# A change to a kernel

A Trainium2 kernel in Tile. Each change is traced through the code before it is run; then its result is given, and at the end why.

## The inputs

From the reference program:

~~~python
D_MODEL = 1024
BATCH = 1
SEQ = 512
DEPTH = 2
GRID_W = 64
CTX_LEN = 256
N_EVEN = (DEPTH + 1) // 2
N_ODD = DEPTH // 2
HEAD_DIM = 64
ATT_HEADS = D_MODEL // (2 * HEAD_DIM)
KV_HEADS = ATT_HEADS // 4
Q_DIM = ATT_HEADS * HEAD_DIM
KV_DIM = KV_HEADS * HEAD_DIM
ATT_COLS = Q_DIM + 2 * KV_DIM
WINDOW = 128
BLOCK = 128
SPAN = BLOCK + 2 * WINDOW
AXIS_DIM = HEAD_DIM // 2
ROPE_BASE = 10000.0
RWKV_N = 64
RWKV_HEADS = D_MODEL // (2 * RWKV_N)
RWKV_DIM = RWKV_HEADS * RWKV_N
DECAY_LORA = 64
ICLR_LORA = 64
GATE_LORA = 128
RWKV_COLS = 3 * RWKV_DIM + DECAY_LORA + ICLR_LORA + GATE_LORA
RWKV_SPLITS = [RWKV_DIM, 2 * RWKV_DIM, 3 * RWKV_DIM,
               3 * RWKV_DIM + DECAY_LORA, 3 * RWKV_DIM + DECAY_LORA + ICLR_LORA]
IN_COLS = ATT_COLS + RWKV_COLS
FOURIER_GROUPS = 4
D_FF = 4 * D_MODEL
N_MOD = 6
NORM_EPS = 1e-6
GN_EPS = 64e-5
NEG_INF = -1e30
kernel_name = "hybrid_swa_rwkv7_fnet_dit"
_drawn_inputs = setup_inputs
def setup_inputs(seed: int = 0) -> dict:
    key = jax.random.key(seed)
    ks = iter(jax.random.split(key, 40))
    nrm = lambda shape, s: jax.random.normal(next(ks), shape, jnp.float32) * s
    uni = lambda shape: jax.random.uniform(next(ks), shape, jnp.float32, 0.0, 0.6)
    D = D_MODEL
    return {
        "x": nrm((BATCH, SEQ, D), 1.0),
        "c": nrm((BATCH, D), 1.0),
        "ctx": nrm((BATCH, CTX_LEN, D), 1.0),
        "c_ctx": nrm((D,), 1.0),
        "ada_w": nrm((DEPTH, D, N_MOD * D), 0.5 * D ** -0.5),
        "ada_b": nrm((DEPTH, N_MOD * D), 0.01),
        "norm1_g": 1.0 + nrm((DEPTH, D), 0.02),
        "norm2_g": 1.0 + nrm((DEPTH, D), 0.02),
        "mix_w_in": nrm((N_EVEN, D, IN_COLS), D ** -0.5),
        "mix_w_out": nrm((N_EVEN, Q_DIM + RWKV_DIM, D), (Q_DIM + RWKV_DIM) ** -0.5),
        "attn_sink": nrm((N_EVEN, ATT_HEADS), 0.5),
        "shift_mu_prev": uni((N_EVEN, RWKV_COLS)),
        "shift_mu_next": uni((N_EVEN, RWKV_COLS)),
        "decay_w0": nrm((N_EVEN, 2, RWKV_DIM), 0.5),
        "decay_w2": nrm((N_EVEN, 2, DECAY_LORA, RWKV_DIM), 0.1),
        "iclr_a0": nrm((N_EVEN, 2, RWKV_DIM), 0.5),
        "iclr_a2": nrm((N_EVEN, 2, ICLR_LORA, RWKV_DIM), 0.1),
        "gate_g2": nrm((N_EVEN, GATE_LORA, RWKV_DIM), GATE_LORA ** -0.5),
        "key_kk": 0.85 + nrm((N_EVEN, RWKV_DIM), 0.05),
        "key_ka": 1.0 + nrm((N_EVEN, RWKV_DIM), 0.05),
        "bonus_rk": nrm((N_EVEN, RWKV_HEADS, RWKV_N), 0.1),
        "lnx_g": 1.0 + nrm((N_EVEN, RWKV_DIM), 0.02),
        "lnx_b": nrm((N_EVEN, RWKV_DIM), 0.01),
        "fourier_w_out": nrm((N_ODD, D, D), D ** -0.5),
        "mlp_w1": nrm((DEPTH, D, D_FF), D ** -0.5),
        "mlp_w2": nrm((DEPTH, D_FF, D), D_FF ** -0.5),
        "final_g": 1.0 + nrm((D,), 0.02),
    }
def setup_inputs(seed=0):
    import zlib
    import numpy as np
    out = dict(_drawn_inputs(seed))
    spreads = {}
    factors = {'ctx': 3.378,
     'norm1_g': 8.0,
     'norm2_g': 18.454,
     'attn_sink': 8.0,
     'decay_w2': 4.517,
     'key_kk': 200.0,
     'key_ka': 55.536,
     'lnx_g': 200.0,
     'lnx_b': 200.0,
     'final_g': 21.271,
     'decay_w0': 7.11,
     'iclr_a0': 6.245,
     'fourier_w_out': 4.443}
    for name, (base, spread) in spreads.items():
        noise = np.random.default_rng([zlib.crc32(name.encode()), seed]).standard_normal(out[name].shape)
        drawn = base * np.exp(spread * noise) if base else spread * noise
        out[name] = __import__('jax').numpy.asarray(drawn.astype(out[name].dtype))
    for name, factor in factors.items():
        out[name] = (out[name] * factor).astype(out[name].dtype)
    return out
~~~

## The kernel

This version passes the check below. Parts that the changes do not touch are left out, as marked.

~~~python
import numpy as np
import concourse.bass as bass
import concourse.tile as tile
from concourse import mybir
F32 = mybir.dt.float32
F32R = mybir.dt.float32r
AF = mybir.ActivationFunctionType
ALU = mybir.AluOpType
AX = mybir.AxisListType
PSUM = bass.MemoryType.PSUM
DRAM = bass.MemoryType.DRAM
D, T, C = 1024, 512, 256
SGB, STB = 10, 5
# ... lines 14 to 16 left out
_VEC = {}
# ... lines 18 to 28 left out
NV = _vec_layout()
def V(t, name, i=None, n=1):
    a, b = _VEC[name]
    if i is None:
        return t[:, a:b]
    return t[:, a + i : a + i + n]
_CST = {}
# ... lines 36 to 46 left out
def _consts():
    c = np.zeros((128, NCST), np.float32)
    def put(name, a):
        lo, hi = _CST[name]
# ... lines 51 to 53 left out
    blk = np.kron(np.eye(2), np.ones((64, 64)))
    put("cent", eye - blk / 64.0)
    p = np.arange(128)
    src = (p // 32) * 32 + (p % 32 + 16) % 32
# ... lines 58 to 68 left out
    sc = np.ones((128, 512), np.float32)
# ... lines 70 to 88 left out
def _dft():
# ... lines 90 to 94 left out
    cs = np.concatenate([C1, S1], 1).reshape(2, 128, 256).transpose(1, 0, 2).reshape(128, 512)
# ... lines 96 to 102 left out
    return cs.astype(np.float32), d2.astype(np.float32)
def host(inp):
# ... lines 105 to 107 left out
    col = lambda v: A(v.reshape(-1, 128).T)
    r["xT"] = A(f["x"][0].T.reshape(8, 128, T))
    r["cT"] = A(f["ctx"][0].T.reshape(8, 128, C))
    vec = np.zeros((128, NV), np.float32)
    def put(name, a):
        lo, hi = _VEC[name]
        vec[:, lo:hi] = a
    put("n1g0", col(f["norm1_g"][0]))
    put("n2g0", col(f["norm2_g"][0]))
    put("n1g1", col(f["norm1_g"][1]))
    put("n2g1", col(f["norm2_g"][1]))
# ... lines 119 to 131 left out
    put("rk", col(f["bonus_rk"][0].reshape(-1)))
# ... lines 133 to 136 left out
    r["vec"] = vec
    r["cst"] = _consts()
    r["cs"], r["d2"] = _dft()
# ... lines 140 to 143 left out
    colT = lambda w, o: w[:, o : o + 128].T
# ... lines 145 to 154 left out
    rows = [np.concatenate([wo[64 * j : 64 * j + 64], wo[256 + 64 * j : 320 + 64 * j]]) for j in range(4)]
    wo2 = np.concatenate(rows + [wo[512:]])
    r["wout"] = np.stack([chunk(wo2[:, 128 * m : 128 * m + 128]) for m in range(8)])
    w1, w2 = f["mlp_w1"], f["mlp_w2"]
    r["w1"] = A(w1.reshape(2, 8, 128, 32, 128).transpose(0, 3, 2, 1, 4).reshape(2, 32, 128, 1024))
# ... lines 160 to 171 left out
def body(tc, I, out, dbg=None):
    nc = tc.nc
    from contextlib import ExitStack
    es = ExitStack()
    act, dve, pool, pe = nc.scalar, nc.vector, nc.gpsimd, nc.tensor
    const = es.enter_context(tc.tile_pool(name="const", bufs=1))
    wp = es.enter_context(tc.tile_pool(name="wp", bufs=1))
    ps = es.enter_context(tc.tile_pool(name="ps", bufs=1, space=PSUM))
    dr = es.enter_context(tc.tile_pool(name="dr", bufs=1, space=DRAM))
    PSB = {"mm": 3, "rk": 2, "ch": 2, "iv": 1}
    def pst(tag, shape=(128, 512), name="ps"):
        return ps.tile(list(shape), F32, tag=tag, bufs=PSB[tag], name=name)
    vec = const.tile([128, NV], F32, name="vec")
    nc.sync.dma_start(vec, I["vec"])
    NC1 = _CST["cos"][0]
    cst = const.tile([128, NC1], F32, name="cst")
    nc.scalar.dma_start(cst, I["cst"][:, :NC1])
# ... lines 189 to 192 left out
    ones1 = K("ones")
# ... lines 194 to 196 left out
    ngt = wp.tile([128, 384], F32, tag="st", bufs=STB, name="ngt")
    nc.scalar.dma_start(ngt, I["cst"][:, _CST["mS"][0] : _CST["mS"][1]])
# ... lines 199 to 201 left out
    adv = const.tile([128, 80], F32, name="adv")
    AB0 = const.tile([128, 8, 4], F32, name="AB0")
    AM = const.tile([128, 4, 8], F32, name="AM")
    mcf = const.tile([128, 14], F32, name="mcf")
    dve.tensor_tensor(mcf, V(vec, "mup"), V(vec, "mun"), ALU.add)
    dve.tensor_scalar(mcf, mcf, -1.0, 1.0, ALU.mult, ALU.add)
    hb = const.tile([128, 16], F32, name="hb")
    dve.tensor_scalar(hb, vec[:, _VEC["w0"][0] : _VEC["a0"][1]], 0.5, None, ALU.mult)
    kac = const.tile([128, 8], F32, name="kac")
    dve.tensor_scalar(kac[:, 0:4], V(vec, "kka"), -0.5, 1.0, ALU.mult, ALU.add)
    dve.tensor_scalar(kac[:, 4:8], V(vec, "kka"), 0.5, None, ALU.mult)
    sink8 = const.tile([128, 8], F32, name="sink8")
    dve.tensor_scalar(sink8, V(vec, "sink"), 8.0, None, ALU.mult)
    b1 = const.tile([128, 8], F32, name="b1")
    dve.tensor_scalar(b1, V(vec, "adb0", 8, 8), 1.0, None, ALU.add)
    sT = const.tile([128, 8, 2], F32, name="sT")
    sg_ = const.tile([128, 16], F32, name="sg_")
    act.activation(sg_, V(vec, "cc"), AF.Tanh, scale=0.5)
    dve.tensor_scalar(sg_, sg_, 0.5, 0.5, ALU.mult, ALU.add)
    for w in range(2):
        dve.tensor_tensor(sT[:, :, w], sg_[:, 8 * w : 8 * w + 8], V(vec, "cc", 8 * w, 8), ALU.mult)
    sB = const.tile([128, 1024], F32, name="sB")
    dmae = [nc.sync, nc.scalar]
    def loadh(ap):
        st = wp.tile([128, 512], F32, tag="st", bufs=STB, name="st")
        nc.sync.dma_start(st, ap)
        return st
    def split_w(parts):
        r = []
        for st in parts:
            hi = wp.tile([128, 512], F32R, tag="whi", bufs=3, name="whi")
            lo = wp.tile([128, 512], F32R, tag="wlo", bufs=3, name="wlo")
            act.copy(hi, st)
            dve.tensor_tensor(lo, st, hi, ALU.subtract)
            r.append((hi, lo))
        return r
    def load(ap):
        return [loadh(ap[:, 512 * o : 512 * o + 512]) for o in range(2)]
    def mm3(o, w, k, x, first, last):
        sl = slice(128 * (k % 4), 128 * (k % 4) + 128)
        whi, wlo = w[k // 4][0][:, sl], w[k // 4][1][:, sl]
# ... lines 243 to 249 stand in the diff
            act.activation(sq, xs[k], AF.Square)
            if acc is None:
                acc = sq
            else:
                a2 = h2(pt, shape=(128, n), name="sqa")
                (eng or dve).tensor_tensor(a2, acc, sq, ALU.add)
                acc = a2
        nt = n // 128
        p1 = pst(tag)
        for i in range(nt):
            pe.matmul(p1[:, i : i + 1], acc[:, 128 * i : 128 * i + 128], ones1, start=True, stop=True)
        ms = pool_.tile([128, 4], F32, tag="ms", bufs=2, name="ms")
# ... lines 262 to 267 stand in the diff
        rb = h2(pg, shape=(128, n), name="rb")
        act.copy(rb, p2[:, :n])
        return rb
    def mod_split(pool_, x, rb, a, b, hi, lo, n, pg="E"):
        t = h2(pg, shape=(128, n), name="ht")
        dve.scalar_tensor_tensor(t, x, a, rb, ALU.mult, ALU.mult)
        act.activation(hi, t, AF.Identity, bias=b)
        dve.scalar_tensor_tensor(lo, t, b, hi, ALU.add, ALU.subtract)
    def mark(name):
        if dbg is not None and "_marks" in dbg:
            dbg["_marks"].append((int(nc.get_next_instruction_name().split("-")[1]), name))
# ... lines 279 to 284 left out
    def ada_bg(upto):
        while ada_state["i"] < upto:
            i = ada_state["i"]
            col = adv[:, i : i + 1]
            for u in range(2):
                st = loadh(I["adaB"][i][:, 512 * u : 512 * u + 512])
                su = sB[:, 512 * u : 512 * u + 512]
                if i < NPA:
                    pool.tensor_tensor(st, st, su, ALU.mult)
                    act.activation(st, st, AF.Identity, accum_out=ad2[:, i, u : u + 1])
                else:
                    dve.tensor_tensor_reduce(st, st, su, 1.0, col if u else V(vec, "adb", i), ALU.mult, ALU.add, col)
            ada_state["i"] += 1
            if i == NPA - 1:
                pool.tensor_tensor(adv[:, :NPA], ad2[:, :, 0], ad2[:, :, 1], ALU.add)
                pool.tensor_tensor(adv[:, :NPA], adv[:, :NPA], V(vec, "adb", 0, NPA), ALU.add)
    p1 = ExitStack()
    H = es.enter_context(tc.tile_pool(name="H", bufs=1, reuse_waits="tile"))
    HB = {"E": 8, "op": 24, "sg": SGB, "ed": 4}
# ... lines 304 to 309 left out
    def sub(t, base, dims):
        a = t[:]
        return bass.AP(tensor=a.tensor, offset=a.offset + base, ap=[a.ap[0]] + dims)
    es0 = ExitStack()
    P0 = es0.enter_context(tc.tile_pool(name="P0", bufs=1, reuse_waits="tile"))
    GRP = 3
    st0, xs, cs_, wg = [], [], [], []
    for g in range(2):
        for i in range(4):
            for k in range(2):
                st = h2("op", name="st0")
                nc.sync.dma_start(st, I["adaA"][g, i][:, 512 * k : 512 * k + 512])
                st0.append(st)
        if g == 0:
            for k in range(8):
                t = h2("sg", name=f"x{k}")
                nc.sync.dma_start(t, I["xT"][k])
                xs.append(t)
    mark("ada0")
    bc = lambda c, n: c.unsqueeze(2).to_broadcast([128, n, 2])
    def arow(w, n, pt, pa, mats):
# ... lines 331 to 334 left out
        for u in range(n):
            pe.transpose(pt[:, w, u, :], row[:, 128 * u : 128 * u + 128], ident[0:2, 0:2])
    def aab(pt, j, n):
        js = slice(j, j + n)
        dve.tensor_tensor(AB0[:, js, 0:2], pt[:, 0], bc(V(vec, "adb0", j, n), n), ALU.add)
        dve.tensor_tensor(AB0[:, js, 2:4], pt[:, 1], bc(b1[:, js], n), ALU.add)
        dve.tensor_tensor(AB0[:, js, 2:4], AB0[:, js, 2:4], bc(V(vec, "n1g0", j, n), n), ALU.mult)
    pt = pst("iv", (128, 2, 4, 2))
    arow(0, 4, pt, pst("ch"), st0[0:8])
    rbx = norm_rows(P0, xs, T, "rk", "op")
    arow(1, 4, pt, pst("ch"), st0[8:16])
    aab(pt, 0, 4)
    for m in range(GRP):
        w = []
        for st in load(I["win"][m]):
            hi = P0.tile([128, 512], F32R, tag="gh", bufs=2 * GRP, name="gh")
            lo = P0.tile([128, 512], F32R, tag="gl", bufs=2 * GRP, name="gl")
            act.copy(hi, st)
            dve.tensor_tensor(lo, st, hi, ALU.subtract)
            w.append((hi, lo))
        wg.append(w)
    for k in range(8):
        t = P0.tile([128, C], F32, name=f"c{k}")
        nc.sync.dma_start(t, I["cT"][k])
        cs_.append(t)
    adaT = []
    sC = P0.tile([128, 1024], F32, name="sC")
    for i in range(8):
        if i == 4:
            for w, t in ((0, sB), (1, sC)):
                nc.sync.dma_start(t, I["crow"][:, 1024 * w : 1024 * w + 1024].to_broadcast([128, 1024]))
                sr = P0.tile([128, 1024], F32, tag="jk", bufs=2, name="sr")
                act.activation(sr, t, AF.Tanh, scale=0.5)
                dve.tensor_scalar(sr, sr, 0.5, 0.5, ALU.mult, ALU.add)
                dve.tensor_tensor(t, sr, t, ALU.mult)
        st = P0.tile([128, 1024], F32, tag="st0", bufs=6, name="st0")
        nc.sync.dma_start(st, I["adaM"][i] if i < 4 else I["adaT"][i - 4])
        adaT.append(st)
    hx, hc = [], []
    gl_ = [pst("mm") for m in range(GRP)]
    gc_ = [pst(t) for t in ("rk", "ch", "ch")]
    def gctx(m):
        return gc_[m][:, :C]
    def lat(j):
        hi, lo = h2("op", F32R, name="hhi"), h2("op", F32R, name="hlo")
        mod_split(P0, xs[j], rbx, AB0[:, j, 2:3], AB0[:, j, 0:1], hi, lo, T, "op")
        hx.append((hi, lo))
        for m in range(GRP):
            mm3(gl_[m], wg[m], j, hx[j], j == 0, j == 7)
    hct = []
    def con(j):
        if j % 2 == 0:
            hct.append((h2("E", F32R, (128, 2, C), "hchi"), h2("E", F32R, (128, 2, C), "hclo")))
        hi, lo = (t[:, j % 2, :] for t in hct[j // 2])
        h = cs_[j]
        pool.tensor_tensor(h, h, rbc, ALU.mult)
        act.activation(h, h, AF.Identity, scale=AB0[:, j, 3:4], bias=AB0[:, j, 1:2])
        act.copy(hi, h)
        dve.tensor_tensor(lo, h, hi, ALU.subtract)
        hc.append((hi, lo))
        for m in range(GRP):
            mm3(gctx(m), wg[m], j, hc[j], j == 0, j == 7)
    sums = P0.tile([128, 4, 4], F32, name="sums")
    def asum(i, w, eng):
        o = sums[:, i // 2, 2 * (i % 2) + w : 2 * (i % 2) + w + 1]
        if eng is dve:
# ... lines 401 to 406 left out
    def aset(w):
        for u in range(2):
            b = 6 + u
            dve.tensor_scalar(AB0[:, b, w : w + 1], sums[:, u, w : w + 1], V(vec, "adb0", b), None, ALU.add)
            dve.tensor_scalar(AB0[:, b, 2 + w : 3 + w], sums[:, u, 2 + w : 3 + w], b1[:, b : b + 1], V(vec, "n1g0", b), ALU.add, ALU.mult)
    for j in range(4):
        lat(j)
    pt = pst("iv", (128, 2, 2, 2))
# ... lines 415 to 476 left out
    def key(hp, pl, pc):
# ... lines 478 to 481 left out
        act.activation(kr, k, AF.Copy, scale=V(vec, "kkk", hp))
# ... lines 483 to 491 left out
        for off, n in ((0, C), (C, T)):
            pb = pst("rk")
# ... lines 494 to 501 left out
    x1 = lambda a, lat: X1[1 + a][:] if lat else X1[0][:, a, :]
# ... lines 503 to 514 left out
    def lora(hp):
        mark(f"lora{hp}")
        L_ = h2("sg", F32R, (128, 2, 256), f"LW{hp}")
        st = wp.tile([128, 2, 256], F32, tag="st", bufs=STB, name="lwst")
        nc.sync.dma_start(st, I["lw"][hp])
        hi = wp.tile([128, 2, 256], F32R, tag="whi", bufs=3, name="lwhi")
        act.copy(hi, st)
        for a, (h_, l_) in enumerate(((0, 64), (64, 0))):
            act.copy(L_[h_ : h_ + 64, a, :], st[h_ : h_ + 64, a, :])
            dve.tensor_tensor(L_[l_ : l_ + 64, a, :], st[l_ : l_ + 64, a, :], hi[l_ : l_ + 64, a, :], ALU.subtract)
        for a in range(2):
            r = slice(0, 64) if a == 0 else slice(64, 128)
            for d in range(2):
                cols = slice(128 * d, 128 * d + 128)
                th = p4((128, TC), "th")
                for lat, o, n in ((0, 0, C), (1, C, T)):
                    p = pst("ch")
                    pe.matmul(p[:, :n], L_[:, a, cols], x1(a, lat), start=True, stop=False)
                    pe.matmul(p[:, :n], L_[r, a, cols], X2[lat][r], start=False, stop=True)
                    act.activation(th[:, o : o + n], p[:, :n], AF.Tanh, scale=0.5, bias=hb[:, 8 * a + 4 * d + hp : 8 * a + 4 * d + hp + 1])
# ... lines 535 to 544 left out
    def prep(i):
        mark(f"prep{i}")
# ... lines 547 to 549 left out
        for d in range(2):
# ... lines 551 to 561 left out
            act.activation(W, L, AF.Exp, scale=-KAPPA)
            iW = L
            act.activation(iW, L, AF.Exp, scale=KAPPA)
# ... lines 565 to 567 left out
            o.wc.append(wc)
            for c in range(2):
                cs = slice(64 * c, 64 * c + 64)
                if lat:
                    p_ = h2("op", shape=(128, 4, 128), name="pr")
                else:
                    if c == 0:
                        p2 = h2("ed", shape=(128, 2, 4, 64), name="pr")
                    p_ = p2[:, c]
                W3, k3 = W[:, :, cs], kk[:, :, cs]
# ... lines 578 to 583 left out
                if lat:
                    pool.tensor_tensor(p_[:, :, 64:128], r[:, :, cs], W3, ALU.mult)
                o.PR[d].append(p_)
            qa = W
            dve.scalar_tensor_tensor(qa, ta, 1.0, kk, ALU.add, ALU.mult)
            for hp in range(4):
                act.activation(ta[:, hp, :], ta[:, hp, :], AF.Identity, scale=kac[:, 4 + hp : 5 + hp], bias=kac[:, hp : hp + 1])
            pool.tensor_tensor(ta, ta, k, ALU.mult)
            g_, q_ = (0, 64) if d == 0 else (64, 0)
            for c in range(2):
                cs = slice(64 * c, 64 * c + 64)
                gq = h2("op", shape=(128, 4, 128), name="gq")
                dve.scalar_tensor_tensor(gq[:, :, q_ : q_ + 64], qa[:, :, cs], 0.5, iW[:, :, cs], ALU.mult, ALU.mult)
                dve.tensor_tensor(gq[:, :, g_ : g_ + 64], ta[:, :, cs], iW[:, :, cs], ALU.mult)
                o.GQ[d].append(gq)
        o.wcs = P.tile([128, 2, 2, 4], F32, tag="wcs", bufs=3, name="wcs")
        for d in range(2):
            src = o.wc[d].rearrange("p h c -> p c h")
            pool.tensor_copy(o.wcs[:, :, d, :], src if d == 0 else src[:, ::-1, :])
        return o
    def chunkmats(i, o):
        mark(f"EB{i}")
        lat = i >= 2
        wd = 128 if lat else 64
        o.AB = [P.tile([128, 2, 4, 2, 64], F32, tag="ab", bufs=6, name="ab") for d in range(2)]
        o.ED, o.NAT = [{}, {}], [{}, {}]
        for j in range(2):
            for d in range(2):
                c = j if d == 0 else 1 - j
                if lat:
                    ed = h2("sg", shape=(128, 4, 2, 64), name="ed")
                for hh in range(2):
                    rows = slice(64 * hh, 64 * hh + 64)
                    p = pst("rk", (128, 4, 128))
                    for hp in range(4):
                        pe.matmul(p[:, hp, :wd], o.GQ[d][c][rows, hp, :], o.PR[d][c][rows, hp, :wd], start=True, stop=True)
                    mk = K("mAB")[:, 64 * d : 64 * d + 64].unsqueeze(1).to_broadcast([128, 4, 64])
                    dve.tensor_tensor(o.AB[d][:, c, :, hh, :], p[:, :, 0:64], mk, ALU.mult)
                    if lat:
                        mk = K("mED")[:, 64 * d : 64 * d + 64].unsqueeze(1).to_broadcast([128, 4, 64])
                        dve.tensor_tensor(ed[:, :, hh, :], p[:, :, 64:128], mk, ALU.mult)
                if lat:
                    nc.sync.dma_start(edd[i - 2, d, c], ed)
# ... lines 627 to 633 left out
    def naturals(i, o):
        mark(f"nat{i}")
        for j in range(2):
            for d in range(2):
                c = j if d == 0 else 1 - j
                if i == 5 and j == 1:
                    continue
                gq = o.GQ[d][c]
                for hp in range(4):
                    act.activation(gq[:, hp, :], gq[:, hp, :], AF.Copy, scale=o.wc[d][:, hp, c : c + 1])
                nat = gq.rearrange("p h t -> p (h t)")
                p = pst("rk")
                for hp in range(4):
                    pe.transpose(p[:, 128 * hp : 128 * hp + 128], gq[:, hp, :], ident)
                act.copy(nat, p)
                o.NAT[d][c] = nat
# ... lines 650 to 652 left out
    def inverse(i, o):
        mark(f"inv{i}")
        ABf = [o.AB[d].rearrange("p c h e t -> p (c h e) t") for d in range(2)]
        Mp, tt = p4((128, 1024), "Minv"), p4((128, 1024), "Mt")
        M, Mt = Mp[:, 0:512], tt
        Dg = dr.tile([2, 2, 16, 1024], F32, tag="Dg", bufs=2, name="Dg")
        rows = lambda u, d: slice(64 * u + 32 * d, 64 * u + 32 * d + 32)
        for d in (1, 0):
            qo = 64 if d == 0 else 0
            for b in range(2):
                nc.sync.dma_start(Dg[d, b].rearrange("p (i t) -> i p t", t=32), ABf[d][qo + 32 * b : qo + 32 * b + 32, :, 32 * b : 32 * b + 32])
            Df = Dg[d].rearrange("b p e -> (b p) e")
            for u in range(2):
                if d:
                    nc.sync.dma_start(Mt[rows(u, d), :], Df)
                else:
# ... lines 669 to 686 stand in the diff
        for m in (2, 4, 8):
            n, s = 8 // m, 66 * m
            for step in range(2):
                if step == 0:
                    a, b, sb_, rb_ = (Mp, m), (R, 33 * m), s, 32
                else:
                    a, b, sb_, rb_ = (R, 0), (pp, 0), m * m, m
                for w in range(n):
                    dve.tensor_tensor(sub(tt, m * m * m * w, [[m * m, m], [m, m], [1, m]]), sub(a[0], a[1] + s * w, [[32, m], [0, m], [1, m]]),
                                      sub(b[0], b[1] + sb_ * w, [[0, m], [1, m], [rb_, m]]), ALU.mult)
                out_ = sub(pp, 0, [[m * m, n], [m, m], [1, m]]) if step == 0 else sub(R, m, [[s, n], [32, m], [1, m]])
# ... lines 698 to 733 left out
        p = pst("iv", (128, 16, 32))
# ... lines 735 to 739 left out
        p = pst("iv", (128, 16, 32))
# ... lines 741 to 743 left out
        act.activation(ABf[0][64:96, :, 32:64], p[64:96], AF.Copy, scale=-1.0)
# ... lines 745 to 750 left out
    def chain_step(i, j, o, vp):
        mark(f"chain{i}")
# ... lines 753 to 757 left out
        pv = pst("ch")
        for d in range(2):
            for hp in range(4):
                pe.matmul(pv[Gr[d], 128 * hp : 128 * hp + 128], vp[d][:, hp, 64 * cc[d] : 64 * cc[d] + 64], ident, start=True, stop=True)
# ... lines 762 to 766 left out
        pz = pst("ch", (128, 4, 2, 64))
# ... lines 768 to 777 left out
        pu = pst("ch", (128, 4, 2, 64))
# ... lines 779 to 783 left out
        act.activation(vu[0][Qr[0], :], puf[Qr[0], :], AF.Copy, scale=-1.0)
        dve.tensor_scalar(vu[1][Qr[1], :], puf[Qr[1], :], -1.0, None, ALU.mult)
        Sn = None
        if not last:
            Sn = Sbd[SS["i"] % 2]
            SS["i"] += 1
            psn = pst("ch", (128, 2, 4, 64))
            for hp in range(4):
                for d in range(2):
                    for hh in range(2):
                        rows = slice(64 * hh, 64 * hh + 64)
                        pe.matmul(psn[rows, d, hp, :], o.NAT[d][cc[d]][:, hcol(hp, hh)], vu[d][:, hcol(hp, hh)], start=True, stop=True)
            f8 = lambda t: t.rearrange("p d h t -> p (d h) t")
            if S is not None:
                tm = P.tile([128, 8, 64], F32, tag="tm", bufs=1, name="tm")
                for hh in range(2):
                    rows = slice(64 * hh, 64 * hh + 64)
                    pool.tensor_tensor(tm[rows], f8(S)[rows, :, rows], o.wcs[rows, j].rearrange("p d h -> p (d h)").unsqueeze(2).to_broadcast([64, 8, 64]), ALU.mult)
            for hh in range(2):
                rows = slice(64 * hh, 64 * hh + 64)
                if S is None:
                    act.copy(f8(Sn)[rows, :, rows], f8(psn)[rows])
                else:
                    dve.tensor_tensor(f8(Sn)[rows, :, rows], f8(psn)[rows], tm[rows], ALU.add)
        if i >= 2:
            py = pst("ch", (128, 2, 4, 64))
            for hp in range(4):
                for d in range(2):
                    for hh in range(2):
                        rows = slice(64 * hh, 64 * hh + 64)
                        pe.matmul(py[rows, d, hp, :], S[:, d, hp, rows], o.PR[d][cc[d]][:, hp, 64:128], start=True, stop=False)
                    for hh in range(2):
                        rows = slice(64 * hh, 64 * hh + 64)
                        pe.matmul(py[rows, d, hp, :], vu[d][:, hcol(hp, hh)], o.ED[d][cc[d]][:, hp, hh, :], start=False, stop=True)
            for d in range(2):
                w = HW[i][d]
                if w not in y:
                    y[w] = h2("E", shape=(128, 4, 128), name="y")
# ... lines 822 to 827 left out
    def vproj(hp, pl, pc):
        mark(f"vproj{hp}")
        spill("v", hp, shifted(5 + hp, z3("v"), pl, pc))
    def rproj(hp, pl):
        mark("rproj")
        spill("r", hp, shifted(9 + hp, z3("r", shape=(128, T)), pl), 2)
    def stp(shape=(128, 512), name="st"):
        return wp.tile(list(shape), F32, tag="st", bufs=STB, name=name)
# ... lines 836 to 897 left out
        act.activation(zg, zg, AF.Tanh, scale=0.5)
# ... lines 899 to 905 left out
    def attn1(b):
# ... lines 907 to 925 left out
        for kv in range(2):
            a = 64 * kv
            for j in range(4):
                h = 4 * kv + j
                js = slice(128 * j, 128 * j + 128)
                sl, sc = pst("mm"), pst("mm")
# ... lines 932 to 936 left out
                scr = wp.tile([128, 512], F32, tag="st", bufs=STB, name="scr")
                dve.tensor_tensor_reduce(scr[:, :nk], sl[:, :nk], mS[:, mofs : mofs + nk], 1.0, -3.0e38, ALU.add, ALU.max, mx[:, h, 0:1])
                dve.tensor_reduce(mx[:, h, 1:2], sc[:, :C], AX.X, ALU.max)
# ... lines 940 to 944 left out
        dve.tensor_tensor(esk, sink8, nm, ALU.subtract)
        act.activation(esk, esk, AF.Exp, scale=0.125)
        dve.tensor_scalar(nm, nm, -1.0, None, ALU.mult)
        pt = pst("mm")
        pe.transpose(pt[0:8, 0:128], nm, ident)
        mh = P.tile([8, 128], F32R, tag="mh", bufs=1, name="mh")
        ml = P.tile([8, 128], F32R, tag="ml", bufs=1, name="ml")
        act.copy(mh, pt[0:8, 0:128])
        dve.tensor_tensor(ml, pt[0:8, 0:128], mh, ALU.subtract)
        for kv in range(2):
            o = 64 if kv == 0 else 0
            for part, mt in ((0, mh), (32, ml)):
                pool.dma_start(Q2[kv][o + part : o + part + 1, :].rearrange("p (j q) -> p j q", j=4), mt[4 * kv : 4 * kv + 4, :])
        at[b] = (Qst, Q2, esk)
    def attn2(b):
        mark("attn2")
        Qst, Q2, esk = at.pop(b)
        t0, t1 = span(b)
        po = pst("mm")
# ... lines 964 to 966 left out
        for i, (kt, eg) in enumerate(zip(keyt, edge)):
            pts = []
            for kv in range(2):
                p = pst("mm")
                pe.matmul(p, Kst[kv][:, kt : kt + 128], Qst[kv], start=True, stop=False)
                pe.matmul(p, K2[kv][:, kt : kt + 128], Q2[kv], start=False, stop=not eg)
                if eg:
                    ng = mSr[:, 256 * (2 - eg) : 256 * (2 - eg) + 128].unsqueeze(1).to_broadcast([128, 4, 128])
                    pe.matmul(p, identr, ng, start=False, stop=True)
                pT = stp(name="pT")
                act.activation(pT, p, AF.Exp, scale=0.125)
                pts.append(pT)
# ... lines 979 to 984 left out
        pd = pst("mm")
        for kv in range(2):
            for j in range(4):
                h = 4 * kv + j
                pe.matmul(pd[:, h : h + 1], accs[kv][:, 128 * j : 128 * j + 128], ones1, start=True, stop=True)
# ... lines 990 to 992 left out
        pb = pst("mm")
        for j in range(4):
            for kv in range(2):
                h = 4 * kv + j
                pe.matmul(pb[64 * kv : 64 * kv + 64, 128 * j : 128 * j + 128], den[:, h : h + 1].to_broadcast([128, 64]), ident, start=True, stop=True)
        rb = stp(name="rb")
        act.copy(rb, pb)
        for j in range(4):
            js = slice(128 * j, 128 * j + 128)
            dve.tensor_tensor(att[j][:, 128 * b : 128 * b + 128], po[:, js], rb[:, js], ALU.mult)
    bond = dr.tile([4, 128, 4, 128], F32, name="bond")
    def bonus(w):
        mark("bonus")
        k, v, r = (page(kd, w, stp) for kd in ("k", "v", "r"))
        for hp in range(4):
            dve.scalar_tensor_tensor(r[:, hp, :], r[:, hp, :], V(vec, "rk", hp), k[:, hp, :], ALU.mult, ALU.mult)
        p = pst("mm", (128, 4, 128))
        pe.matmul(p.rearrange("p h t -> p (h t)"), K("blk"), r.rearrange("p h t -> p (h t)"), start=True, stop=True)
        dve.tensor_tensor(v, v, p, ALU.mult)
        nc.sync.dma_start(bond[w - 2], v)
    def hq(name):
        return h2("op", F32R, name=name)
    def halves(src):
        hi, lo = hq("mhi"), hq("mlo")
        act.copy(hi, src)
        dve.tensor_tensor(lo, src, hi, ALU.subtract)
        return hi, lo
    def outhalf(m, half, ins):
        w = split_w([loadh(I["wout"][m][:, 512 * half : 512 * half + 512])])
        p = pst("mm")
        for k in range(4):
            mm3(p, w, k, ins[k], k == 0, k == 3)
# ... lines 1025 to 1027 left out
    def outA(ms):
        mark("outprojA")
        if not ah:
            ah.extend(halves(att[j]) for j in range(4))
        for m in ms:
            xo = h2("sg", name="xo")
            nc.sync.dma_start(xo, I["xT"][m])
            p = outhalf(m, 0, ah)
            dve.scalar_tensor_tensor(xo, p, adv[:, m : m + 1], xo, ALU.mult, ALU.add)
            x1_.append(xo)
    rws = []
    g2 = []
    def read(w):
        mark("read")
        if not rws:
            rws.extend((hq("rwhi"), hq("rwlo")) for hp in range(4))
            g2.append(cpg("g2"))
            nc.sync.dma_start(g2[0], I["g2"])
# ... lines 1046 to 1049 left out
        pcn = pst("rk", (128, 4, 128))
# ... lines 1051 to 1055 left out
        pvv = pst("ch")
# ... lines 1057 to 1061 left out
        pool.tensor_tensor(vr, vs, pw.to_broadcast([128, 8]), ALU.pow)
        pbv = pst("rk", (128, 4, 128))
        for hp in range(4):
            for hh in range(2):
                pe.matmul(pbv[64 * hh : 64 * hh + 64, hp, :], vr[:, 2 * hp + hh : 2 * hp + hh + 1].to_broadcast([128, 64]), ident, start=True, stop=True)
        p = pst("ch", (128, 4, 128))
        for hp in range(4):
            pe.matmul(p[:, hp, :], g2[0][:, 128 * hp : 128 * hp + 128], zg, start=True, stop=True)
        for hp in range(4):
            dve.scalar_tensor_tensor(yc[:, hp, :], yc[:, hp, :], V(vec, "lng", hp), pbv[:, hp, :], ALU.mult, ALU.mult)
            dve.scalar_tensor_tensor(yc[:, hp, :], yc[:, hp, :], V(vec, "lnb", hp), bon[:, hp, :], ALU.add, ALU.add)
        dve.tensor_tensor(yc, yc, p, ALU.mult)
        sl = slice(128 * (w - 2), 128 * (w - 1))
        for hp in range(4):
            act.copy(rws[hp][0][:, sl], yc[:, hp, :])
            dve.tensor_tensor(rws[hp][1][:, sl], yc[:, hp, :], rws[hp][0][:, sl], ALU.subtract)
    late = []
    ADM = range(9, 20)
    def tile_(m, post, ctx=True):
        pr = inproj(m, ctx)
        if m > 4:
            ada_bg(min(ada_state["i"] + (2 if m in ADM else 1), 24))
        while late:
# ... lines 1085 to 1101 stand in the diff
        tile_(9 + hp, lambda pl, pc, hp=hp: rproj(hp, pl), ctx=False)
    def flush():
        while late:
            late.pop(0)()
    def qtile(j):
        tile_(16 + j, lambda pl, pc: qproj(j, pl), ctx=False)
    fill = {
        0: [lambda: attn1(0), lambda: attn2(0)],
        1: [lambda: attn1(1)],
        2: [lambda: attn2(1), lambda: bonus(3), lambda: bonus(4)],
        3: [lambda: attn1(2), lambda: attn2(2), lambda: bonus(2)],
        4: [lambda: attn1(3), lambda: attn2(3), lambda: bonus(5)],
        5: [lambda: outA(range(8)), lambda: read(3), lambda: read(4)],
# ... lines 1115 to 1121 stand in the diff
    tile_(14, attk)
# ... lines 1123 to 1138 stand in the diff
        ada_bg(14 + 2 * i)
    for w in (2, 5):
        read(w)
    ada_bg(24)
# ... lines 1143 to 1153 stand in the diff
    def xt(name):
        return h2("sg", name=name)
    def zq(name, dt=F32R, shape=(128, 512)):
# ... lines 1157 to 1190 stand in the diff
                act.copy(hi, s)
                dve.tensor_tensor(lo, s, hi, ALU.subtract)
                zs.append((hi, lo))
            nx = []
            for m in range(8):
                p = pst("mm")
                for kh in range(2):
                    if l == 0:
                        ada_bg(40 + 28 * half + 12 * (2 * m + kh + 1) // 16)
                    w = split_w(load(I["w2"][l, half, m, kh]))
                    for k in range(8):
                        mm3(p, w, k, zs[8 * kh + k], kh == 0 and k == 0, kh == 1 and k == 7)
# ... lines 1203 to 1226 stand in the diff
                    hi, lo = hs[2 * g + k]
                    sl = slice(128 * t, 128 * t + 128)
                    ch, cl = cshi[:, 256 * k : 256 * k + 256], cslo[:, 256 * k : 256 * k + 256]
                    pe.matmul(p[:, gi, :], hi[:, sl], ch, start=k == 0, stop=False)
# ... lines 1231 to 1238 stand in the diff
        st = tq("d2")
        nc.scalar.dma_start(st, I["d2"][t])
        hi, lo = hq("d2hi"), hq("d2lo")
        act.copy(hi, st)
        dve.tensor_tensor(lo, st, hi, ALU.subtract)
        d2.append((hi, lo))
    U = []
    for g in range(4):
        pp = pst("mm"), pst("mm")
        for w in range(2):
            o = pp[0][:, 0:258] if w == 0 else pp[1][:, 0:256]
# ... lines 1250 to 1255 left out
        u1 = zq("u1hi", shape=(128, 258)), zq("u1lo", shape=(128, 258))
        u2 = zq("u2", shape=(128, 2, 256))
        u2 = u2[:, 0, :], u2[:, 1, :]
        for u, p_, n in ((u1, pp[0], 258), (u2, pp[1], 256)):
            act.copy(u[0], p_[:, :n])
            dve.tensor_tensor(u[1], p_[:, :n], u[0], ALU.subtract)
        U.append((u1, u2))
    px = pst("mm")
    ax = zq("ax", shape=(128, 4, 2, 4))
    for t in range(4):
        hi, lo = ax[:, t, 0, :], ax[:, t, 1, :]
        for gp in range(2):
            act.copy(hi[:, 2 * gp : 2 * gp + 2], AB[t, gp][0][:, :, 128])
            act.copy(lo[:, 2 * gp : 2 * gp + 2], AB[t, gp][1][:, :, 128])
# ... lines 1270 to 1272 left out
        pe.matmul(px[0:4, 0:258], lo, m[0], start=False, stop=t == 3)
    uxh, uxl = zq("uxh", shape=(4, 258)), zq("uxl", shape=(4, 258))
    act.copy(uxh, px[0:4, 0:258])
    dve.tensor_tensor(uxl, px[0:4, 0:258], uxh, ALU.subtract)
    fx = []
    for i in range(2):
        fxh, fxl = zq("fxh", shape=(4, 512)), zq("fxl", shape=(4, 512))
        fst = wp.tile([4, 512], F32, tag="st", bufs=STB, name="fst")
        nc.sync.dma_start(fst, I["fwx"][:, 512 * i : 512 * i + 512])
        act.copy(fxh, fst)
        dve.tensor_tensor(fxl, fst, fxh, ALU.subtract)
        fx.append((fxh, fxl))
    x3 = []
    for m in range(8):
        st = load(I["fw"][m])
        wa, wb = tq("wa"), tq("wb")
        pool.tensor_tensor(wa, st[0], st[1], ALU.add)
        dve.scalar_tensor_tensor(wb, st[0], K("onez"), st[1], ALU.mult, ALU.subtract)
        w = split_w([wa, wb])
        pp, pq = pst("mm"), pst("mm")
        for g in range(4):
            mm3(pp[:, 0:258], w, g, U[g][0], g == 0, False)
        ms = slice(128 * (m % 4), 128 * (m % 4) + 128)
        fxh, fxl = fx[m // 4]
        pe.matmul(pp[:, 0:258], fxh[:, ms], uxh, start=False, stop=False)
        pe.matmul(pp[:, 0:258], fxh[:, ms], uxl, start=False, stop=False)
        pe.matmul(pp[:, 0:258], fxl[:, ms], uxh, start=False, stop=True)
        for g in range(4):
            mm3(pq[:, 0:256], w, 4 + g, U[g][1], g == 0, g == 3)
        gt = adv[:, 48 + m : 49 + m]
        qg = tq("qg", (128, 256))
        act.activation(qg, pq[:, 0:256], AF.Copy, scale=gt)
        xn = xt("x3")
        dve.scalar_tensor_tensor(xn[:, 0:256], pp[:, 0:256], gt, x2[m][:, 0:256], ALU.mult, ALU.add)
        dve.scalar_tensor_tensor(xn[:, 256:512], pp[:, 256:0:-1], gt, x2[m][:, 256:512], ALU.mult, ALU.add)
# ... lines 1308 to 1316 stand in the diff
        o = tq("o")
        dve.scalar_tensor_tensor(o, x4[m], V(vec, "fg", m), rb, ALU.mult, ALU.mult)
        dmae[m % 2].dma_start(out[m], o)
    p2.close()
    es.close()
_OUT = (8, 128, T)
def kernel(**inputs):
    import concourse.bacc as bacc
    from concourse.bass_utils import run_bass_kernel_spmd
    arrays = host(inputs)
    nc = bacc.Bacc("TRN2", target_bir_lowering=False, num_devices=1)
    I = {k: nc.dram_tensor(k + "_in", a.shape, F32, kind="ExternalInput").ap() for k, a in arrays.items()}
    out = nc.dram_tensor("y_out", _OUT, F32, kind="ExternalOutput").ap()
    with tile.TileContext(nc, schedule_with_timeline_sim=True) as tc:
        body(tc, I, out)
    res = run_bass_kernel_spmd(nc, [{k + "_in": a for k, a in arrays.items()}], core_ids=[0])
    y = res.results[0]["y_out"]
    return np.ascontiguousarray(y.reshape(D, T).T)[None]
~~~

## The check

Each version is built for the chip and then run in the instruction-level simulator with its race detector on. The run must end, and the outputs must be finite and agree with the reference within bounds. A version can fail by a data race, a semaphore race, a deadlock, NaN or inf, wrong values, a read of memory that it has not written, or a refusal by the build. The simulator fills memory that was never written with NaN and refuses most reads of bytes that still belong to an earlier tile. Tile gives a tile its slot at its first write; tiles of one tag take their slots in the order in which the code first writes them, while other ready work may be reordered; a deadlock over slots is found when the kernel is built.

## Change 1, to the kernel above

~~~diff
--- before.py
+++ after.py
@@ -243,7 +243,7 @@
         pe.matmul(o, whi, x[0], start=first, stop=False)
         pe.matmul(o, whi, x[1], start=False, stop=False)
         pe.matmul(o, wlo, x[0], start=False, stop=last)
-    def norm_rows(pool_, xs, n, tag, pg="E", pt="E", eng=None):
+    def norm_rows(pool_, xs, n, tag, pg="E", pt="E", eng=None, bcast=True):
         acc = None
         for k in range(8):
             sq = h2(pt, shape=(128, n), name="sq")
@@ -262,6 +262,8 @@
         dve.tensor_scalar(ms[:, :nt], p1[:, :nt], 1.0 / D, 1e-6, ALU.mult, ALU.add)
         rs = pool_.tile([128, 4], F32, tag="rs", bufs=2, name="rs")
         pool.tensor_tensor(rs[:, :nt], ms[:, :nt], pw.to_broadcast([128, nt]), ALU.pow)
+        if not bcast:
+            return rs
         p2 = pst(tag)
         for i in range(nt):
             pe.matmul(p2[:, 128 * i : 128 * i + 128], rs[:, i : i + 1].to_broadcast([128, 128]), ident, start=True, stop=True)
@@ -669,18 +671,15 @@
                     nc.sync.dma_start(M[rows(u, d), :], Df[:, 0:512])
             if d == 0:
                 nc.sync.dma_start(Mt[rows(1, 0), 0:496], Df[:, 528:1024])
-        blk = lambda t, r, o: t[r, o : o + 512].rearrange("p (i t) -> p i t", t=32)[:, :, 0:16]
+        def part(t, r, o, dims):
+            a = t[r, o : o + 1]
+            return bass.AP(tensor=a.tensor, offset=a.offset, ap=[a.ap[0]] + dims)
+        by_row, by_col = [[32, 16], [1, 16]], [[1, 16], [32, 16]]
         for u in range(2):
             r = rows(u, 1)
-            for to, fr in ((0, 528 * u), (16, 512)):
-                n = 496 if to + fr > 512 + 16 or fr == 528 else 512
-                dst = bass.AP(tensor=M.tensor, offset=M[r, to : to + 1].offset, ap=[M[r, 0:1].ap[0], [32, 16], [1, 16]])
-                src = bass.AP(tensor=Mt[r, 0:1].tensor, offset=Mt[r, fr : fr + 1].offset, ap=[Mt[r, 0:1].ap[0], [1, 16], [32, 16]])
-                act.copy(dst, src)
-        r = rows(1, 0)
-        dst = bass.AP(tensor=M.tensor, offset=M[r, 0:1].offset, ap=[M[r, 0:1].ap[0], [32, 16], [1, 16]])
-        src = bass.AP(tensor=Mt[r, 0:1].tensor, offset=Mt[r, 0:1].offset, ap=[Mt[r, 0:1].ap[0], [32, 16], [1, 16]])
-        act.copy(dst, src)
+            act.copy(part(M, r, 0, by_row), part(Mt, r, 528 * u, by_col))
+            act.copy(part(M, r, 16, by_row), part(Mt, r, 512, by_col))
+        act.copy(part(M, rows(1, 0), 0, by_row), part(Mt, rows(1, 0), 0, by_row))
         R = Rt
         dve.tensor_scalar(sub(R, 1, [[66, 8]]), sub(Mp, 1, [[66, 8]]), -1.0, None, ALU.mult)
         pp = P.tile([128, 128], F32, tag="pp", bufs=1, name="pp")
@@ -1085,17 +1084,24 @@
             late.pop(0)()
         late.append(lambda: post(*pr))
     O = {}
+    PC, PI, PS = 0, 0, 0
+    def pri(n):
+        return tc.high_priority(offset=n) if n else ExitStack()
     def stage(i):
-        O[i] = prep(i)
-        chunkmats(i, O[i])
-        naturals(i, O[i])
+        with pri(PS):
+            O[i] = prep(i)
+            chunkmats(i, O[i])
+            naturals(i, O[i])
+    def invert(i):
+        with pri(PI):
+            inverse(i, O[i])
     tile_(0, lowrank)
     for hp in range(4):
         tile_(1 + hp, lambda pl, pc, hp=hp: key(hp, pl, pc))
         late.append(lambda hp=hp: lora(hp))
     tile_(5, lambda pl, pc: vproj(0, pl, pc))
     late.append(lambda: stage(0))
-    late.append(lambda: inverse(0, O[0]))
+    late.append(lambda: invert(0))
     for hp in range(1, 4):
         tile_(5 + hp, lambda pl, pc, hp=hp: vproj(hp, pl, pc))
     for hp in range(4):
@@ -1115,7 +1121,7 @@
     }
     late.append(lambda: stage(1))
     rope_tables()
-    late.append(lambda: inverse(1, O[1]))
+    late.append(lambda: invert(1))
     for j in range(4):
         qtile(j)
     tile_(13, lambda pl, pc: gproj(pl), ctx=False)
@@ -1123,16 +1129,17 @@
     tile_(15, attv)
     flush()
     stage(2)
-    inverse(2, O[2])
+    invert(2)
     for i in range(6):
         vp = [page("v", w, cpg) for w in HW[i]]
         if i >= 2:
             load_ed(i, O[i])
         for j in range(2):
-            chain_step(i, j, O[i], vp)
+            with pri(PC):
+                chain_step(i, j, O[i], vp)
         if i < 3:
             stage(i + 3)
-            inverse(i + 3, O[i + 3])
+            invert(i + 3)
         for f in fill[i]:
             f()
         del O[i]
@@ -1143,11 +1150,22 @@
     for j in range(4):
         dump(f"att{j}", att[j])
     mark("outproj")
+    def later_A(i, sc, g):
+        dve.scalar_tensor_tensor(AM[:, i, :], adv[:, sc : sc + 8], 1.0, V(vec, g), ALU.add, ALU.mult)
+    US = []
+    def scaled(x, ai, k):
+        a = AM[:, ai, k : k + 1]
+        hi, lo = hq("uhi"), hq("ulo")
+        act.activation(hi, x, AF.Copy, scale=a)
+        dve.scalar_tensor_tensor(lo, x, a, hi, ALU.mult, ALU.subtract)
+        US.append((hi, lo))
+    later_A(0, 16, "n2g0")
     x1 = []
     for m in range(8):
         p = outhalf(m, 1, rws)
         dve.scalar_tensor_tensor(x1_[m], p, adv[:, m : m + 1], x1_[m], ALU.mult, ALU.add)
         x1.append(x1_[m])
+        scaled(x1[m], 0, m)
     p1.close()
     p2 = ExitStack()
     Q = p2.enter_context(tc.tile_pool(name="Q", bufs=1, reuse_waits="tile"))
@@ -1157,34 +1175,54 @@
         return Q.tile(list(shape), dt, tag="zq", bufs=34, name=name)
     def tq(name, shape=(128, 512)):
         return h2("E", shape=shape, name=name)
-    def later_A(i, sc, g):
-        dve.scalar_tensor_tensor(AM[:, i, :], adv[:, sc : sc + 8], 1.0, V(vec, g), ALU.add, ALU.mult)
-    later_A(0, 16, "n2g0")
     for m in range(8):
         dump(f"x1_{m}", x1[m])
-    def normed(xs, ai, sh):
+    NG = 3
+    def mlp(l, xs, ai, sh, gt, nxt):
+        mark(f'mlp{l}norm')
+        us = US[:]
+        US.clear()
+        gs = []
+        for f in range(NG):
+            st = load(I["w1"][l, f])
+            pr = [tq("wb") for u in range(2)]
+            for u in range(2):
+                b = adv[:, sh + 4 * u : sh + 4 * u + 4].unsqueeze(2).to_broadcast([128, 4, 128])
+                pool.tensor_tensor(pr[u].rearrange("p (k c) -> p k c", k=4), st[u].rearrange("p (k c) -> p k c", k=4), b, ALU.mult)
+            w = split_w(st)
+            p = pst("ch" if f < 2 else "iv")
+            for k in range(8):
+                mm3(p, w, k, us[k], k == 0, k == 7)
+            pool.tensor_tensor(pr[0], pr[0], pr[1], ALU.add)
+            for n in (256, 128):
+                pool.tensor_tensor(pr[0][:, 0:n], pr[0][:, 0:n], pr[0][:, n : 2 * n], ALU.add)
+            pb = pst("rk")
+            pe.matmul(pb[:, 0:1], pr[0][:, 0:128], ones1, start=True, stop=True)
+            wb = Q.tile([128, 1], F32, tag="wbs", bufs=NG, name="wbs")
+            act.copy(wb, pb[:, 0:1])
+            gs.append((p, wb))
         rb = norm_rows(Q, xs, T, "rk")
         hs = []
         for k in range(8):
             hi, lo = hq("hhi"), hq("hlo")
             mod_split(Q, xs[k], rb, AM[:, ai, k : k + 1], adv[:, sh + k : sh + k + 1], hi, lo, T)
             hs.append((hi, lo))
-        return hs
-    def mlp(l, xs, ai, sh, gt):
-        mark(f'mlp{l}norm')
-        hs = normed(xs, ai, sh)
         mark(f'mlp{l}')
         for half in range(2):
             zs = []
             for f in range(16):
                 if l == 0:
                     ada_bg(24 + 28 * half + f)
-                w = split_w(load(I["w1"][l, 16 * half + f]))
-                p = pst("mm")
-                for k in range(8):
-                    mm3(p, w, k, hs[k], k == 0, k == 7)
                 r = tq("r")
-                act.activation(r, p, AF.Relu)
+                if half == 0 and f < NG:
+                    dve.tensor_tensor(r, gs[f][0], rb, ALU.mult)
+                    act.activation(r, r, AF.Relu, bias=gs[f][1])
+                else:
+                    w = split_w(load(I["w1"][l, 16 * half + f]))
+                    p = pst("mm")
+                    for k in range(8):
+                        mm3(p, w, k, hs[k], k == 0, k == 7)
+                    act.activation(r, p, AF.Relu)
                 s = tq("s")
                 act.activation(s, r, AF.Square)
                 hi, lo = zq("zhi"), zq("zlo")
@@ -1203,24 +1241,44 @@
                 xn = xt("xn")
                 dve.scalar_tensor_tensor(xn, p, adv[:, gt + m : gt + m + 1], xs[m], ALU.mult, ALU.add)
                 nx.append(xn)
+                if half == 1:
+                    nxt(xn, m)
             xs = nx
         return xs
-    x2 = mlp(0, x1, 0, 8, 24)
+    fou = {}
+    def pre_fourier(x, m):
+        if m == 0:
+            later_A(1, 40, "n1g1")
+            later_A(2, 64, "n2g1")
+            cst_st = Q.tile([128, 512], F32, name="cs")
+            nc.sync.dma_start(cst_st, I["cs"])
+            cshi, cslo = zq("cshi"), zq("cslo")
+            act.copy(cshi, cst_st)
+            dve.tensor_tensor(cslo, cst_st, cshi, ALU.subtract)
+            fou["cs"] = cshi, cslo
+            fou["B"] = []
+            for gp in range(2):
+                p = pst("ch", (128, 2, 256))
+                for gi in range(2):
+                    for k in range(2):
+                        c = 32 + 4 * gp + 2 * gi + k
+                        pe.matmul(p[:, gi, :], adv[:, c : c + 1].to_broadcast([128, 128]), cst_st[:, 256 * k : 256 * k + 256], start=k == 0, stop=k == 1)
+                t = tq("Bc", (128, 2, 256))
+                act.copy(t, p)
+                fou["B"].append(t)
+        scaled(x, 1, m)
+    x2 = mlp(0, x1, 0, 8, 24, pre_fourier)
     for m in range(8):
         dump(f"x2_{m}", x2[m])
-    later_A(1, 40, "n1g1")
-    later_A(2, 64, "n2g1")
     mark('fourier')
-    hs = normed(x2, 1, 32)
-    cst_st = tq("cs")
-    nc.sync.dma_start(cst_st, I["cs"])
-    cshi, cslo = zq("cshi"), zq("cslo")
-    act.copy(cshi, cst_st)
-    dve.tensor_tensor(cslo, cst_st, cshi, ALU.subtract)
+    rs = norm_rows(Q, x2, T, "rk", bcast=False)
+    hs = US[:]
+    US.clear()
+    cshi, cslo = fou["cs"]
     AB = {}
     for t in range(4):
         for gp in range(2):
-            p = pst("mm", (128, 2, 256))
+            p = pst(("mm", "ch")[(2 * t + gp) % 5 > 2], (128, 2, 256))
             for gi in range(2):
                 g = 2 * gp + gi
                 for k in range(2):
@@ -1231,8 +1289,10 @@
                     pe.matmul(p[:, gi, :], hi[:, sl], cl, start=False, stop=False)
                     pe.matmul(p[:, gi, :], lo[:, sl], ch, start=False, stop=k == 1)
             hi, lo = zq("abhi", shape=(128, 2, 256)), zq("ablo", shape=(128, 2, 256))
-            act.copy(hi, p)
-            dve.tensor_tensor(lo, p, hi, ALU.subtract)
+            ab = tq("ab", (128, 2, 256))
+            dve.scalar_tensor_tensor(ab.rearrange("p a b -> p (a b)"), p.rearrange("p a b -> p (a b)"), rs[:, t : t + 1], fou["B"][gp].rearrange("p a b -> p (a b)"), ALU.mult, ALU.add)
+            act.copy(hi, ab)
+            dve.tensor_tensor(lo, ab, hi, ALU.subtract)
             AB[t, gp] = (hi, lo)
     d2 = []
     for t in range(4):
@@ -1308,9 +1368,10 @@
         pool.tensor_tensor(xn[:, 1:256], xn[:, 1:256], qg[:, 1:256], ALU.subtract)
         pool.tensor_tensor(xn[:, 257:512], xn[:, 257:512], qg[:, 255:0:-1], ALU.add)
         x3.append(xn)
+        scaled(xn, 2, m)
     for m in range(8):
         dump(f"x3_{m}", x3[m])
-    x4 = mlp(1, x3, 2, 56, 72)
+    x4 = mlp(1, x3, 2, 56, 72, lambda x, m: None)
     mark('final')
     rb = norm_rows(Q, x4, T, "rk")
     for m in range(8):
~~~

### Trace

1. Hunks in order.
- `norm_rows` gains `bcast`; with False it returns `rs` ([128,4], pool Q, `bufs=2`) and skips the `p2` bank and `rb`.
- `inverse`: the block copies go through `part`; `blk`, `n`, `dst` and `src` disappear.
- `pri`, `PC, PI, PS = 0, 0, 0`, `invert`: wrappers around `stage`, `inverse`, `chain_step`.
- `later_A` moves up; `scaled` makes two "op" tiles per x chunk into `US`; `later_A(0, 16, "n2g0")` now precedes the out-projection loop.
- `mlp`: three w1 groups are started before the norm in banks "ch", "ch", "iv"; new tiles `pr` (tag "E") and `wbs`; callback `nxt` in half 1.
- `pre_fourier`: `later_A(1)`, `later_A(2)`, DFT constants and bias tables `Bc`, all at m == 0 of half 1.
- Fourier: banks alternate "mm"/"ch"; `ab` applies `rs` and `Bc`.
- x3 loop calls `scaled(xn, 2, m)`; the second `mlp` takes a do-nothing callback.

2. `inverse`. For u=0 the old pairs (to, fr) were (0,0) and (16,512); for u=1, (0,528) and (16,512). The new code gives `528 * u` into 0 and 512 into 16 with the same steps: destination [[32,16],[1,16]], source [[1,16],[32,16]]. The rows(1,0) copy uses by_row on both sides, as before. The addresses are identical. Whether a left-out line uses `blk` cannot be seen.

3. `pri(0)` evaluates to `ExitStack()`, a valid empty context. All three constants are 0, so no priority changes, and `invert(i)` calls `inverse(i, O[i])` when the closure runs, after `stage(i)` has filled `O[i]`. Nothing moves.

4. Does `scaled` run out of "op" slots (24) in the out-projection? `rws` holds 4 pairs = 8, read until `outhalf(7, 1, rws)`. `US` adds 2 per m: 2 at m=0, 8 at m=3, 16 at m=7. The sum is 24. The `ah` tiles were last read in `outA`, in program order before this loop, so their release depends on nothing later. The count just fits.

5. `hs` in `mlp` then asks for 16 "op" slots while `us` holds 16; the `rws` slots give 8, and the rest wait for `us` to be read by the `mm3` calls of f = 0..2. Those need `st`, `whi`/`wlo` and the banks, none of which waits for `hs`. No cycle. In half 1 the callback's 16 tiles come after the last `mm3(p, w, k, hs[k], ...)`, so `hs` can be freed first.

6. PSUM: gs p take "ch" twice (2 bufs) and "iv" once (1 buf), and stay until `dve.tensor_tensor(r, gs[f][0], rb, ALU.mult)`. Between them `pb`, `p1`, `p2` use "rk" with 2 bufs, and each is evacuated by a copy or DVE op that does not wait for the gs banks. The DVE multiply has one PSUM input, which the Trainium skill's PSUM page permits, and GpSimd touches only SBUF here. Closed.

7. Is the algebra right? h = x·a·rb + b, so w1ᵀh = rb·w1ᵀ(ax) + w1ᵀb. `pr[u]` multiplies chunk 4u+k by `adv[:, sh + 4*u + k]`; the adds fold 512 to 256 and then 128; the matmul with `ones1` sums partitions into [128,1]. The Relu takes it as bias per f row. For mlp 0, `sh` = 8 reads columns 8..15, written by `ada_bg(24)`. Correct.

8. "zq" has 34 slots: `zs` of half 1 holds 32, `cshi`/`cslo` take the last 2. Half 0's `zs` have earlier readers only. "E" has 8: two `Bc` stay live, and the norm needs `acc`, `sq`, `a2`. No exhaustion shows. Q grows by `cs`, 2 KiB, plus `wbs`; a total cannot be formed from the printed lines.

9. `pre_fourier` moved reads of `adv` from after the whole of mlp 0 to m == 0 of half 1. Who has written those columns then? `ada_bg(upto)` writes columns while `i < upto`. At half 1, f = 15: `24 + 28 * half + f` = 67. In the m loop, `40 + 28 * half + 12 * (2 * m + kh + 1) // 16` gives:
- m=0, kh=0: 68 + 12//16 = 68.
- m=0, kh=1: 68 + 24//16 = 69.
- m=3, kh=1: 68 + 96//16 = 74.
- m=7, kh=1: 68 + 192//16 = 80.

So when `nxt(xn, 0)` is traced, columns 0..68 are written.

10. Each read against that bound. `later_A(1, 40, "n1g1")` reads 40..47: written. The bias table's `c = 32 + 4 * gp + 2 * gi + k` runs 32..39: written. `later_A(2, 64, "n2g1")` executes `dve.scalar_tensor_tensor(AM[:, i, :], adv[:, sc : sc + 8], 1.0, ...)`, reading 64..71. Columns 69, 70 and 71 have no writer yet: column 69 comes at m=1, kh=0 (68 + 36//16 = 70), 70 at m=1, kh=1 (71), 71 at m=2, kh=0 (68 + 60//16 = 71) no, at m=2, kh=1 (68 + 72//16 = 72).

11. Could scheduling rescue it? The later writes are the `col` outputs of `dve.tensor_tensor_reduce` for i = 69..71, traced after the read. Tile orders them behind it as write-after-read, so no schedule puts them first. The other printed `adv` writer covers `adv[:, :NPA]`, filled when `i == NPA - 1`; `ad2` and NPA are defined out of sight. If NPA reached past 71 the group would all be written at once, but `outA` already needs `adv[:, m]` after few ada steps, so NPA is small. No printed line fills `adv` beforehand.

12. Consequence: AM[:, 2, 5:8] is computed from unwritten bytes; it is never recomputed, and `scaled(xn, 2, m)` for m = 5..7 and mlp 1's `mod_split` use it.

13. Remaining: Fourier bank choice `(2*t+gp) % 5 > 2` gives mm, mm, mm, ch, ch, mm, mm, mm; fine. `rs[:, t:t+1]` matches token rows of block t. mlp 1's shift reads 56..63, written.

14. Forecast: the read of adv columns 69..71 before any write happens on every schedule and precedes the NaN that it would spread to AM and the output. No earlier fault was found; the expected failure is the read of unwritten memory, with NaN as its alternative symptom.

Verdict before the run: it reads memory that it has not written, or goes out of bounds (chance of passing: 4 in 100).

### Result

The version read memory that it had not written, or went out of bounds.

~~~text
RuntimeError: Attempt to read data for sbuf tensor adv_78 (id: 12) accessed memory that's partially uninitialized
~~~

## Trying a fix

Step 10 of the trace found this. The uninitialized part of `adv_78` in the message is columns 69 to 71, read by `later_A(2, 64, "n2g1")`. It must follow `ada_bg(72)` yet precede the x3 loop's `scaled`; placing it after `mlp(0, ...)`, with 80 columns written, supplies both.

~~~diff
--- before.py
+++ after.py
@@ -1250,5 +1250,4 @@
         if m == 0:
             later_A(1, 40, "n1g1")
-            later_A(2, 64, "n2g1")
             cst_st = Q.tile([128, 512], F32, name="cs")
             nc.sync.dma_start(cst_st, I["cs"])
@@ -1269,4 +1268,5 @@
         scaled(x, 1, m)
     x2 = mlp(0, x1, 0, 8, 24, pre_fourier)
+    later_A(2, 64, "n2g1")
     for m in range(8):
         dump(f"x2_{m}", x2[m])
~~~

After mlp 0 all 80 columns of `adv` have writers, so the read of 64 to 71 is ordered behind them. The early reads that stay, 40 to 47 and 32 to 39, lie below the bound of 69. No tile is added, so slot and space counts do not move. The build has already accepted the slots; what remains is a value or race fault in the later Fourier or mlp 1 code, which the first run may not have reached. Chance of passing: 88 in 100.

The patched version passed the check.

The run confirms that `adv[:, 64:72]` is written before the moved call reads it, and the check finds no second fault; the patched version was not run on a chip. The patch cures the fault and adds no wait beyond the data. It gives up only the early start of this one product. A call at m == 2 or later of half 1 would also read written columns; no run tested that.

## Why change 1 failed

Tile orders a write behind a read traced before it, so the order in the code decides which value a read gets and no schedule can supply a later one. Before the change both calls, `later_A(1, 40, "n1g1")` and `later_A(2, 64, "n2g1")`, stood after the whole of `mlp(0, ...)`, where the last bound is 80; that position protected them.

The result on a chip would be wrong too (not run): the scales in `AM[:, 2, 5:8]` would come from stale bytes.

The trace in hindsight. The forecast was right. Steps 9 and 10 decided it by running `ada_bg`'s bound for m = 0 to 2 against each moved read; the recount gives the same bounds. Step 11 inferred that the left-out NPA is small from `outA`'s reads of `adv[:, m]`. The first kernel passes with those reads while the printed bounds reach at most 24 there, which bears it out, since a group fill past column 71 would have left those columns unwritten then. Step 2 left open whether an unseen line uses `blk`, and step 8 left the space total open. The patched version keeps those lines and passes, which settles both. The slot and PSUM closures of steps 4 to 6 and 8 hold in the patched version too.

To carry over. When a read of a table filled in pieces is moved earlier into the loop that still fills it, evaluate the fill bound at that trip and compare it with the last index of every moved slice, each call separately.
